# A change to a kernel

A Trainium2 kernel in raw Bass. Each change is traced through the code before it is run; then its result is given, and at the end why.

## The inputs

From the reference program:

~~~python
D_MODEL = 1024
BATCH = 1
SEQ = 1024
DEPTH = 1
CHUNK = 64
Q_BLOCK = 128
HEAD_DIM = D_MODEL // 16
NEG_INF = -1e30
H_A = 4
H_IDX = 4
D_IDX = HEAD_DIM // 2
TOPK_MAX = 256
H_B = 4
CONV_K = 4
H_C = 4
N_PREV_CHUNKS = 8
MAX_REL_PAST = 128
N_REL = CHUNK + MAX_REL_PAST
H_D = 4
DQ_D = HEAD_DIM // 2
W_A = H_A * HEAD_DIM
W_B = H_B * HEAD_DIM
W_C = H_C * HEAD_DIM
W_D = H_D * 2 * DQ_D
W_BRANCH = W_A
N_BRANCH = 4
COL_SIZES = (W_A, W_A, W_A, H_IDX * D_IDX, D_IDX, H_IDX,
             W_B, W_B, W_B, H_B, H_B, W_B,
             W_C, W_C, W_C,
             W_D, W_D, W_D)
C_IN = sum(COL_SIZES)
N_GROUPS = 4
EXPERTS_PER_GROUP = 8
N_EXPERTS = N_GROUPS * EXPERTS_PER_GROUP
TOP_K_INNER = 2
F_EXPERT = D_MODEL // 2
MOE_BLOCK = 128
kernel_name = 'hybrid_gated_dsa_mlstm_band_diffattn_hmoe'
_drawn_inputs = setup_inputs
def setup_inputs(seed: int = 0) -> dict:
    key = jax.random.key(seed)
    ks = jax.random.split(key, 24)
    f32 = jnp.float32
    nl = DEPTH
    def nrm(k, shape, scale):
        return jax.random.normal(k, shape, f32) * scale
    return {
        'x': nrm(ks[0], (BATCH, SEQ, D_MODEL), 1.0),
        'norm_mix_g': 1.0 + nrm(ks[1], (nl, D_MODEL), 0.01),
        'w_in': nrm(ks[2], (nl, D_MODEL, C_IN), D_MODEL ** -0.5),
        'conv_w': nrm(ks[3], (nl, CONV_K, 2 * W_B), CONV_K ** -0.5),
        'conv_b': nrm(ks[4], (nl, 2 * W_B), 0.01),
        'mlstm_i_bias': nrm(ks[5], (nl, H_B), 0.1),
        'mlstm_f_bias': jnp.linspace(3.0, 6.0, H_B, dtype=f32)[None, :] + nrm(ks[6], (nl, H_B), 0.1),
        'mlstm_norm_g': 1.0 + nrm(ks[7], (nl, W_B), 0.01),
        'relpos_bias': nrm(ks[8], (nl, H_C, N_REL), 0.1),
        'diff_lambda': nrm(ks[9], (nl, 4, DQ_D), 0.1),
        'diff_norm_g': 1.0 + nrm(ks[10], (nl, W_D), 0.01),
        'w_branch': nrm(ks[11], (nl, N_BRANCH, W_BRANCH, D_MODEL), W_BRANCH ** -0.5),
        'w_gate': nrm(ks[12], (nl, D_MODEL, N_BRANCH * D_MODEL), D_MODEL ** -0.5),
        'w_out': nrm(ks[13], (nl, D_MODEL, D_MODEL), (N_BRANCH * D_MODEL) ** -0.5),
        'norm_ffn_g': 1.0 + nrm(ks[14], (nl, D_MODEL), 0.01),
        'router_group_w': nrm(ks[15], (nl, D_MODEL, N_GROUPS), D_MODEL ** -0.5),
        'router_group_b': nrm(ks[16], (nl, N_GROUPS), 0.01),
        'router_expert_w': nrm(ks[17], (nl, D_MODEL, N_EXPERTS), D_MODEL ** -0.5),
        'router_expert_b': nrm(ks[18], (nl, N_EXPERTS), 0.01),
        'expert_w1': nrm(ks[19], (nl, N_EXPERTS, D_MODEL, F_EXPERT), D_MODEL ** -0.5),
        'expert_w3': nrm(ks[20], (nl, N_EXPERTS, D_MODEL, F_EXPERT), D_MODEL ** -0.5),
        'expert_w2': nrm(ks[21], (nl, N_EXPERTS, F_EXPERT, D_MODEL), F_EXPERT ** -0.5),
        'final_norm_g': 1.0 + nrm(ks[22], (D_MODEL,), 0.01),
    }
def setup_inputs(seed=0):
    import zlib
    import numpy as np
    out = dict(_drawn_inputs(seed))
    spreads = {}
    factors = {'norm_mix_g': 2.824,
     'conv_b': 27.349,
     'mlstm_i_bias': 64.0,
     'mlstm_norm_g': 45.869,
     'relpos_bias': 8.0,
     'diff_lambda': 4.0,
     'diff_norm_g': 27.688,
     'router_group_b': 31.801,
     'router_expert_b': 11.526,
     'final_norm_g': 31.862,
     'norm_ffn_g': 5.579}
    for name, (base, spread) in spreads.items():
        noise = np.random.default_rng([zlib.crc32(name.encode()), seed]).standard_normal(out[name].shape)
        drawn = base * np.exp(spread * noise) if base else spread * noise
        out[name] = jnp.asarray(drawn.astype(out[name].dtype))
    for name, factor in factors.items():
        out[name] = (out[name] * factor).astype(out[name].dtype)
    return out
~~~

## The kernel

This version passes the check below. Parts that the changes do not touch are left out, as marked.

~~~python
from contextlib import ExitStack
import concourse.bass as bass
from concourse import mybir
F32 = mybir.dt.float32
F32R = mybir.dt.float32r
I32 = mybir.dt.int32
U32 = mybir.dt.uint32
ALU = mybir.AluOpType
ACT = mybir.ActivationFunctionType
AX = mybir.AxisListType
P = 128
SEQ = 1024
DM = 1024
NT = SEQ // P
KC = DM // P
CH = 64
HD = 64
# ... lines 18 to 27 left out
NG, EG, NE = 4, 8, 32
FE = 512
FT = FE // P
CAP = 96
N_OV = (2 * SEQ - NE) // CAP
SLOTS = (NE + N_OV) * CAP
# ... lines 34 to 48 left out
    sem, count = chain
    def link(ins):
        count[0] += 1
        ins.then_inc(sem, 1)
        eng.wait_ge(sem, count[0])
    return link
def build(nc, a):
    ctx = ExitStack()
    with ctx:
        first = 16512
        ctx.enter_context(nc.sbuf_tensor("sbuf_room", [P, 207 * 256], F32))
        def sb(name, shape, at_kb, dt=F32):
            return nc.alloc_sbuf_tensor_at(name, shape, dt, offset=first + int(at_kb * KB))
        early = []
        def sem(name):
            return nc.alloc_semaphore(name=name)
# ... lines 65 to 70 left out
        s.sb, s.sem, s.dram = sb, sem, dram
        s.dve_chain, s.act_chain, s.pool_chain = ((sem(n), [0]) for n in ("dve_chain", "act_chain", "pool_chain"))
        s.psum = ctx.enter_context(nc.psum_tensor("psum", [P, 8, 512], F32))
# ... lines 74 to 100 left out
        def split_high(act, i):
            act.wait_ge(s.w_in[i % 2], 16 * (i // 2 + 1))
            nc.scalar.activation(s.w_hi[i % 2][:, :, :], s.w[i % 2][:, :, :], ACT.Copy).then_inc(s.w_high_done, 1)
# ... lines 104 to 121 left out
        s.h2_rows = dram("h2_rows", [SEQ, DM])
# ... lines 123 to 127 left out
        s.ys = dram("ys", [SLOTS, DM])
        s.y_stored = [sem(f"y_stored{i}") for i in range(2)]
        s.x_in = [sem(f"x_in{i}") for i in range(NT)]
        s.squared = sem("squared")
# ... lines 132 to 134 left out
        s.sem = early_sem
        project(nc, a, s)
        attend(nc, a, s)
        s.sem = late_sem = sem
# ... lines 139 to 142 left out
        numbers = [handle.num for handle in fresh]
        def fresh_sem(name):
            return nc.alloc_semaphore(name=name, num=numbers.pop(0))
        s.x2 = [sb(f"x2_{t}", [P, DM], 32 + 4 * t) for t in range(NT)]
        s.gates = sb("gates", [P, 2, NT], 202)
        s.row_of = sb("row_of", [P, 2 * NT], 202.125, I32)
        s.tok_of = sb("tok_of", [CAP, NE + N_OV], 202.25, I32)
        s.ov_f = sb("ov_f", [1, 2, N_OV], 202.5)
        s.ov_i = sb("ov_i", [1, 2, N_OV], 202.75, I32)
        s.wa = [[sb(f"wa{j}_{q}", [P, 2, 2, FE], (0, 96)[j] + 8 * q) for q in range(4)] for j in range(2)]
        s.wd = [[sb(f"wd{j}_{q}", [P, 2, DM], 128 + 16 * j + 8 * q) for q in range(2)] for j in range(2)]
        s.wa_in = [[sem(f"wa_in{j}_{q}") for q in range(4)] for j in range(2)]
        s.wb_in = [[sem(f"wb_in{j}_{q}") for q in range(2)] for j in range(2)]
        def load_a(eng, e, j, q, done=None):
            eng.dma_start(s.wa[j][q][:, :, :, :], a["expert_up"][bass.ds(e, 1), q].rearrange("o p c m n -> (o p) c m n")
                          ).then_inc(s.wa_in[j][q] if done is None else done, 16)
        def load_b(eng, e, j, q, done=None):
            eng.dma_start(s.wd[j][q][:, :, :], a["expert_down"][bass.ds(e, 1), q].rearrange("o p f n -> (o p) f n")
                          ).then_inc(s.wb_in[j][q] if done is None else done, 16)
        s.load_a, s.load_b = load_a, load_b
        s.sem = fresh_sem
        mix(nc, a, s)
        route(nc, a, s)
        s.sem = late_sem
# ... lines 167 to 169 left out
def project(nc, a, s):
    sb, sem, psum = s.sb, s.sem, s.psum
    xs = sb("xs", [P, NT, DM], 64)
# ... lines 173 to 182 left out
    gain = sb("gain1", [P, DM], 187.25)
    rstd = sb("rstd", [P, NT], 205.125)
    ssq = sb("ssq", [P, NT], 205.25)
# ... lines 186 to 213 left out
    squared = s.squared
# ... lines 215 to 245 left out
    with nc.Block() as block:
# ... lines 247 to 297 left out
        def _(pool):
# ... lines 299 to 311 left out
            pool.tensor_copy(far[:, :, 511 + N_REL:768],
                             rel[:, :, N_REL - 1:N_REL].to_broadcast([P, NH, 768 - 511 - N_REL])).then_inc(far_ready, 1)
# ... lines 314 to 327 left out
        def _(act):
            link = chained(act, s.act_chain)
            def h_out(t):
                for q in range(2):
                    act.wait_ge(xT_ready, 2 * t + q + 1)
                    nc.scalar.activation(s.h_hi[:, 4 * q:4 * q + 4, t * P:(t + 1) * P],
                                         psum[:, (2 * t + q) % 4, :].rearrange("p (c n) -> p c n", n=P),
                                         ACT.Copy).then_inc(h_high, 1)
            def tok_out(t):
                act.wait_ge(tok_ready, t + 1)
                nc.scalar.activation(s.g12[:, t, :], psum[:, 4 + t % 4, W:GW], ACT.Copy)
                nc.scalar.activation(s.oB[:, t, :], psum[:, 4 + t % 4, 0:W], ACT.Copy).then_inc(tok_taken, 1)
            act.wait_ge(eps_ready, 1)
            for t in range(NT + 4):
                if t < NT:
                    act.wait_ge(x_in[t], 16)
                    nc.scalar.activation(relu[t % 2][:, :], xs[:, t, :], ACT.Square,
                                         accum_out=ssq[:, t:t + 1]).then_inc(squared, 1)
                    act.wait_ge(squared, t + 1)
                    nc.scalar.activation(rstd[:, t:t + 1], ssq[:, t:t + 1], ACT.Sqrt, bias=eps[:, 0:1],
                                         scale=1.0 / DM).then_inc(root_ready, 1)
                if t == 1:
                    act.wait_ge(w12_in, 16)
                    for q in range(2):
                        nc.scalar.activation(w12_hi[:, 4 * q:4 * q + 4, :], w12[:, 4 * q:4 * q + 4, :],
                                             ACT.Copy).then_inc(w12_high, 1)
# ... lines 354 to 373 left out
            def v_high(c):
                act.wait_ge(wv_in, 16 * (c + 1))
                for q in range(4):
                    nc.scalar.activation(wv_hi[:, 2 * q:2 * q + 2, :], wv[:, 2 * q:2 * q + 2, :],
                                         ACT.Copy).then_inc(wv_high, 1)
            v_high(0)
            for n in range(4):
                s.after_tile(act, n // 2)
                nc.scalar.activation(idx_qk[:, n // 2, (n % 2) * 512:(n % 2 + 1) * 512], psum[:, n, :],
                                     ACT.Copy).then_inc(idx_proj_taken, 1)
            s.split_high(act, 2)
            n = 0
            for b in idx_blocks:
                for h in range(NH):
# ... lines 388 to 397 left out
                    if n % 3 == 2:
# ... lines 399 to 402 left out
                        nc.scalar.activation(s.v2[:, t, :], psum[:, t % 4, W:2 * W], ACT.Copy).then_inc(tok_taken, 1)
                    n += 1
            act.wait_ge(gate_cols, 1)
            nc.scalar.activation(s.a_tok[:, :, :], psum[:, 4, 0:NT * NH].rearrange("p (t h) -> p t h", h=NH),
                                 ACT.Copy).then_inc(gate_cols_taken, 1)
# ... lines 408 to 410 left out
            def tile_out(i):
                s.after_tile(act, i)
                bank = 4 + 2 * ((i + 1) % 2)
                if i in SPILLED:
                    dst = tile_buf[i % 2][:, :]
                    if i >= T_QC + 2:
                        act.wait_ge(tile_stored[i % 2], 16 * ((i - T_QC) // 2))
                else:
                    dst = tile_home(i)
                    if i == T_QD:
                        act.wait_ge(conv_done, 4)
                nc.scalar.activation(dst, psum[:, bank:bank + 2, :].rearrange("p a b -> p (a b)"),
                                     ACT.Copy).then_inc(proj_taken, 1)
# ... lines 424 to 428 left out
            def v_out(t):
# ... lines 430 to 432 left out
                nc.scalar.activation(v_buf[t % 2][:, :], psum[:, t % 4, :], ACT.Copy).then_inc(tok_taken, 1)
# ... lines 434 to 442 left out
            for n in range(NT // 2):
                act.wait_ge(prep_ready, n + 2)
                nc.scalar.activation(kt[:, 2 * n:2 * n + 2, :].rearrange("p t n -> p (t n)"),
                                     psum[:, n % 2, :], ACT.Copy).then_inc(prep_taken, 1)
            act.wait_ge(b_arg, 1)
            nc.scalar.activation(decay[:, :, :, :], decay[:, :, :, :], ACT.Exp).then_inc(prep_taken, 1)
            for i in range(T_QC, NTT):
# ... lines 450 to 453 left out
                if b == NT:
                    act.wait_ge(squares_summed, 1)
                    nc.scalar.activation(ms[:, :], ms[:, :], ACT.Sqrt, bias=eps[:, 0:1],
                                         scale=1.0 / HD).then_inc(roots, 1)
# ... lines 458 to 843 left out
def attend(nc, a, s):
    sb, sem, psum = s.sb, s.sem, s.psum
# ... lines 846 to 884 left out
    def before(u, of):
        mine = set(of(u))
# ... lines 887 to 920 left out
    with nc.Block() as block:
        @block.sync
        def _(sp):
            def bring(kind, done):
# ... lines 925 to 928 left out
                dst = s.v1 if kind == "C" else s.v2
                sp.dma_start(dst[:, :, :].rearrange("p t n -> p (t n)"), s.spill[n, :, 4 * SEQ:6 * SEQ]
                             ).then_inc(done, 16)
            for k in range(2 * NGT):
# ... lines 933 to 938 left out
                if k in range(16, 30, 2):
                    at = NE + (k - 16) // 2 * N_OV // 7
                    sp.wait_ge(zeros_ready, 1)
                    sp.dma_start(s.ys[at * CAP:(at + N_OV // 7) * CAP, :].rearrange("(b p) n -> p b n", p=CAP),
                                 zeros[:, :].unsqueeze(1).to_broadcast([CAP, N_OV // 7, DM])).then_inc(zeros_stored, 16)
# ... lines 944 to 978 left out
        def _(act):
            link = chained(act, s.act_chain)
            def gate_store(k):
# ... lines 982 to 984 left out
                nc.scalar.activation(gate_out[k % 2][:, :], psum[:, 7, :], ACT.Copy).then_inc(gate_taken, 1)
            at, m = 0, 0
            for u in range(NU + 1):
# ... lines 988 to 997 left out
                def diff_exp(r):
                    nc.scalar.activation(pbuf[bufs(u)[r]][:, 0:wd], slot_cols(r, wd), ACT.Exp,
                                         bias=stat[:, u % 4, 2 + r:3 + r], scale=DI ** -0.5,
                                         accum_out=sums[:, b % 2, h, r:r + 1]).then_inc(exp_done, 1)
                if kind == "D":
                    diff_exp(0)
                elif kind:
                    buf = pbuf[bufs(u)[0]][:, 0:wd]
                    nc.scalar.activation(buf, buf, ACT.Exp, bias=stat[:, u % 4, 0:1], scale=-1.0,
                                         accum_out=sums[:, b % 2, h, 0:1]).then_inc(exp_done, 1)
                if u == NB + 6:
                    act.wait_ge(squares_summed, 1)
                    act.wait_ge(aneg_ready, 1)
                    nc.scalar.activation(ms[:, :], ms[:, :], ACT.Sqrt, bias=eps[:, 0:1],
                                         scale=1.0 / HD).then_inc(roots, 1)
                while u and at < len(groups) and (isinstance(groups[at][0], str) or groups[at][0] < u):
# ... lines 1014 to 1016 left out
                    if isinstance(what, str):
                        c, t0 = g0 % 2, g0 // 2 * 4
                        dst = k_of[what][:, c, t0 * P:(t0 + 4) * P]
                    else:
                        dst = pt[m % 4][:, 0:ng * P]
# ... lines 1022 to 1024 left out
                    nc.scalar.activation(dst, src, ACT.Copy).then_inc(pt_copied, 1)
# ... lines 1026 to 1033 left out
                if u == NU - 2:
                    act.wait_ge(mix_in, 64)
                    nc.scalar.activation(s.wb_hi[0][:, :, :, :], s.wb[0][:, :, :, :], ACT.Copy).then_inc(wb_split, 1)
        @block.vector
        def _(dve):
# ... lines 1039 to 1048 left out
            for u in range(NU + 3):
# ... lines 1050 to 1109 left out
                elif u == NB + 9:
                    yy = q_of["D"][:, :, :].rearrange("p c (t n) -> p c t n", n=P)
                    nc.vector.tensor_tensor(yy, yy, gainD[:, :].rearrange("p (c n) -> p c n", c=2).unsqueeze(2)
                                            .to_broadcast([P, 2, NT, P]), ALU.mult).then_inc(y_ready, 1)
# ... lines 1114 to 1229 left out
def mix(nc, a, s):
    sb, sem, psum = s.sb, s.sem, s.psum
# ... lines 1232 to 1252 left out
    def out_part(t, h, k):
        toks, cols = slice(t * P, (t + 1) * P), slice(h * 512, (h + 1) * 512)
        for i, (x, w) in enumerate(((mix_hi, s.w_out_hi), (mix_hi, s.w_out_lo), (mix_lo, s.w_out_hi))):
# ... lines 1256 to 1261 left out
    with nc.Block() as block:
        @block.sync
        def _(sp):
# ... lines 1265 to 1284 left out
            for t in range(NT):
                sp.wait_ge(up_ready, 4 * KC - 3 + t // 2)
                sp.dma_start(s.x2[t][:, :], a["x"][t * P:(t + 1) * P, :]).then_inc(s.x_in[t], 16)
        @block.tensor
        def _(pe):
            for c, (d, m) in enumerate(steps):
# ... lines 1291 to 1296 left out
                for h in range(2):
                    cols = slice(h * 512, (h + 1) * 512)
                    for k in range(2):
                        if d == 0:
                            pe.wait_ge(y_low, pieces.index((n, k, h)) + 1)
                        for r, (w, x) in enumerate(((w_h, y_hi[n]), (w_h, y_lo[n]), (w_l, y_hi[n]))):
# ... lines 1303 to 1314 left out
        def _(act):
            def high_b(d):
                if d >= 2:
                    act.wait_ge(wb_in[d % 2], 16 * (d // 2))
                nc.scalar.activation(wb_hi[d % 2][:, :, :, :], wb[d % 2][:, :, :, :], ACT.Copy).then_inc(wb_high, 1)
            def high_mix(d):
                act.wait_ge(mixed, d + 1)
                nc.scalar.activation(mix_hi[:, d, :], mixT[:, d, :], ACT.Copy).then_inc(mix_high, 1)
            def high_w(n):
                h, k = halves[n]
                act.wait_ge(up_ready, 4 * KC - 3 + min(n, 3))
                cols = slice(h * 512, (h + 1) * 512)
                nc.scalar.activation(s.w_out_hi[:, k:k + 2, cols], w_out[:, k:k + 2, cols], ACT.Copy).then_inc(w_high, 1)
            for n, k, h in pieces:
                cols = slice(h * 512, (h + 1) * 512)
                nc.scalar.activation(y_hi[n][:, k, cols], raw[n][:, k, cols], ACT.Copy).then_inc(y_high, 1)
            high_b(1)
            for c, (d, m) in enumerate(steps):
# ... lines 1333 to 1344 left out
        def _(dve):
# ... lines 1346 to 1354 left out
            def low_w(n):
                h, k = halves[n]
                dve.wait_ge(w_high, n + 1)
                cols = slice(h * 512, (h + 1) * 512)
                nc.vector.tensor_tensor(s.w_out_lo[:, k:k + 2, cols], w_out[:, k:k + 2, cols],
                                        s.w_out_hi[:, k:k + 2, cols].bitcast(F32), ALU.subtract).then_inc(w_low, 1)
            for i, (n, k, h) in enumerate(pieces):
                cols = slice(h * 512, (h + 1) * 512)
# ... lines 1363 to 1366 left out
            for c, (d, m) in enumerate(steps):
# ... lines 1368 to 1388 left out
def route(nc, a, s):
    sb, sem, psum = s.sb, s.sem, s.psum
    NBLK = NE + N_OV
    gain = sb("gain2", [P, DM], 160)
    h2 = [sb(f"h2_{i}", [P, DM], 164 + 4 * i) for i in range(2)]
    h2T = [sb(f"h2T{i}", [P, KC, P], 192 + 4 * i) for i in range(2)]
    rw = sb("rw", [P, KC, NG + NE], 200)
    rb = sb("rb", [P, NG + NE], 201.25)
    ssq, rms = sb("ssq2", [P, NT], 201.5), sb("rms2", [P, NT], 201.5625)
    eps = sb("eps4", [P, 1], 201.625)
    MORE = (SEQ - 1) // CAP
    hot_b = sb("hot_b", [P, 2 * NT, NBLK], 160)
    hot_c = sb("hot_c", [P, 2 * NT, CAP], 164)
    triu, ones = sb("triu", [P, P], 172), sb("ones", [P, P], 172.5)
    iota_e = sb("iota_e", [P, NE], 173)
    iota_r = sb("iota_r", [P, NE], 173.125)
    iota_c = sb("iota_c", [P, CAP], 173.25)
    iota_b = sb("iota_b", [P, NBLK], 173.75)
    tok_id = sb("tok_id", [P, NT], 174)
    steps_of = sb("steps_of", [P, MORE], 174.0625)
# ... lines 1409 to 1412 left out
    e1, t1, t2 = (sb(f"r_{n}", [P, NE], 177.25 + 0.125 * k) for k, n in enumerate(["e1", "t1", "t2"]))
# ... lines 1414 to 1419 left out
    iota_j = sb("iota_j", [1, N_OV, NE], 184)
    cmpj = sb("cmpj", [1, N_OV, NE], 187)
    picked = sb("r_picked", [P, 2, NT, NE], 190)
    rw_in, gain_in = sem("rw_in"), sem("gain_in")
    out_ready, x2_ready, summed, rooted = sem("out_ready"), sem("x2_ready"), sem("summed4"), sem("rooted")
# ... lines 1425 to 1429 left out
    hot_ready, hot_used = sem("hot_ready"), sem("hot_used")
    lg_taken = sem("lg_taken")
    with nc.Block() as block:
# ... lines 1433 to 1449 left out
        def _(pool):
# ... lines 1451 to 1460 left out
            pool.iota(iota_b[:, :], pattern=[[1, NBLK]], base=0, channel_multiplier=0, **exact)
            pool.iota(iota_j[:, :, :], pattern=[[1, N_OV], [0, NE]], base=0, channel_multiplier=0, **exact)
# ... lines 1463 to 1465 left out
        def _(act):
            for t in range(NT):
                act.wait_ge(const_ready, 4)
                act.wait_ge(summed, t + 1)
                nc.scalar.activation(rms[:, t:t + 1], ssq[:, t:t + 1], ACT.Sqrt, bias=eps[:, 0:1],
                                     scale=1.0 / DM).then_inc(rooted, 1)
                for h in range(2):
# ... lines 1473 to 1475 left out
                    nc.scalar.activation(h2T[t % 2][:, 4 * h:4 * h + 4, :].rearrange("p c n -> p (c n)"),
                                         psum[:, 4 + h, :], ACT.Copy).then_inc(h2T_taken, 1)
# ... lines 1478 to 1482 left out
        def _(dve):
            link = chained(dve, s.dve_chain)
            dve.wait_ge(gain_in, 16)
            def norm(t):
                dve.wait_ge(out_ready, t + 1)
                dve.wait_ge(s.x_in[t], 32)
                x2 = s.x2[t][:, :]
                link(nc.vector.tensor_tensor(x2, psum[:, 2 * (t % 2):2 * (t % 2) + 2, :]
                                             .rearrange("p a b -> p (a b)"), x2, ALU.add))
                nc.vector.engine_nop().then_inc(x2_ready, 1)
# ... lines 1493 to 1495 left out
                nc.vector.tensor_tensor_reduce(out=h2[t % 2][:, :], in0=x2, in1=x2, scale=1.0, scalar=0.0,
                                               op0=ALU.mult, op1=ALU.add, accum_out=ssq[:, t:t + 1]
                                               ).then_inc(summed, 1)
                dve.wait_ge(rooted, t + 1)
                link(nc.vector.reciprocal(rms[:, t:t + 1], rms[:, t:t + 1]))
                nc.vector.scalar_tensor_tensor(out=h2[t % 2][:, :], in0=x2, scalar=rms[:, t:t + 1], in1=gain[:, :],
                                               op0=ALU.mult, op1=ALU.mult).then_inc(h2_ready, 1)
            def first_max(out, x, top, n, m):
                link(nc.vector.tensor_reduce(out=top, in_=x, axis=AX.X, op=ALU.max))
                link(nc.vector.tensor_tensor(t2[:, 0:n], x, top.to_broadcast([P, n]), ALU.is_equal))
                link(nc.vector.tensor_tensor(t2[:, 0:n], t2[:, 0:n], iota_r[:, 0:n], ALU.mult))
                link(nc.vector.tensor_reduce(out=m, in_=t2[:, 0:n], axis=AX.X, op=ALU.max))
                link(nc.vector.tensor_tensor(out, t2[:, 0:n], m.to_broadcast([P, n]), ALU.is_equal))
            def choose(t):
                def col(k):
# ... lines 1511 to 1518 left out
                first_max(og[:, :], lgg, col(0), NG, col(1))
                ins = nc.vector.tensor_tensor(g_d[:, t, :], lgg, col(0).to_broadcast([P, NG]), ALU.subtract)
# ... lines 1521 to 1523 left out
                link(nc.vector.tensor_tensor(e1[:, :].rearrange("p (g e) -> p g e", g=NG),
                                             lge.rearrange("p (g e) -> p g e", g=NG),
                                             og[:, :].unsqueeze(2).to_broadcast([P, NG, EG]), ALU.add))
                first_max(hot[:, 0, t, :], e1[:, :], col(3), NE, col(1))
                link(nc.vector.scalar_tensor_tensor(out=e1[:, :], in0=hot[:, 0, t, :], scalar=-2e30, in1=e1[:, :],
                                                    op0=ALU.mult, op1=ALU.add))
                first_max(hot[:, 1, t, :], e1[:, :], col(4), NE, col(1))
                ins = nc.vector.tensor_tensor(col(5), col(4), col(3), ALU.subtract)
# ... lines 1532 to 1540 left out
                for k in range(2):
                    link(nc.vector.tensor_tensor(t1[:, :], hot[:, k, t, :], iota_e[:, :], ALU.mult))
                    link(nc.vector.tensor_reduce(out=asg[:, 1, k, t:t + 1], in_=t1[:, :], axis=AX.X, op=ALU.add))
# ... lines 1544 to 1549 left out
            link(nc.vector.tensor_reduce(out=v[:, 2, :], in_=g_e[:, :, :], axis=AX.X, op=ALU.add))
# ... lines 1551 to 1553 left out
            link(nc.vector.tensor_tensor(s.gates[:, 0, :], v[:, 7, :], v[:, 2, :], ALU.mult))
            link(nc.vector.tensor_tensor(s.gates[:, 1, :], s.gates[:, 0, :], v[:, 6, :], ALU.mult))
# ... lines 1556 to 1558 left out
            link(nc.vector.tensor_tensor(many[:, :, :], cnt[:, 0, :].unsqueeze(2).to_broadcast([P, NE, MORE]),
                                         steps_of[:, :].unsqueeze(1).to_broadcast([P, NE, MORE]), ALU.is_gt))
            link(nc.vector.tensor_reduce(out=cnt[:, 1, :], in_=many[:, :, :], axis=AX.X, op=ALU.add))
# ... lines 1562 to 1564 left out
            for r, table in ((0, pos), (2, cnt[:, 1, :].unsqueeze(1).to_broadcast([P, NT, NE]))):
# ... lines 1566 to 1568 left out
                link(nc.vector.tensor_reduce(out=asg[:, r, :, :].rearrange("p k t -> p (k t)"),
                                             in_=picked[:, :, :, :].rearrange("p k t e -> p (k t) e"), axis=AX.X,
# ... lines 1571 to 1574 left out
            link(nc.vector.tensor_tensor(some, line(0).unsqueeze(2).to_broadcast([P, 2 * NT, MORE]),
                                         steps_of[:, :].unsqueeze(1).to_broadcast([P, 2 * NT, MORE]), ALU.is_ge))
            link(nc.vector.tensor_reduce(out=line(3), in_=some, axis=AX.X, op=ALU.add))
# ... lines 1578 to 1584 left out
            link(nc.vector.tensor_tensor(line(5), line(5), line(1), ALU.add))
            for k in range(2):
                dve.wait_ge(h2_stored[k], 16 * NT // 2)
            for k in range(2):
                mine = slice(k * NT, (k + 1) * NT)
                nc.vector.tensor_tensor(hot_c[:, mine, :], iota_c[:, :].unsqueeze(1).to_broadcast([P, NT, CAP]),
                                        line(4)[:, mine].unsqueeze(2).to_broadcast([P, NT, CAP]), ALU.is_equal)
                link(nc.vector.tensor_tensor(hot_b[:, mine, :], iota_b[:, :].unsqueeze(1).to_broadcast([P, NT, NBLK]),
                                             line(5)[:, mine].unsqueeze(2).to_broadcast([P, NT, NBLK]), ALU.is_equal))
                nc.vector.tensor_tensor(hot_b[:, mine, :], hot_b[:, mine, :],
                                        tok_id[:, :].unsqueeze(2).to_broadcast([P, NT, NBLK]), ALU.mult
                                        ).then_inc(hot_ready, 1)
            link(nc.vector.scalar_tensor_tensor(out=line(7), in0=line(5), scalar=float(CAP), in1=line(4),
                                                op0=ALU.mult, op1=ALU.add))
            link(nc.vector.tensor_copy(s.row_of[:, :], line(7)))
            dve.wait_ge(hot_used, 1)
            link(nc.vector.tensor_copy(s.tok_of[:, :], psum[0:CAP, 5, 0:NBLK]))
            ends = cnt[0:1, 3, :].unsqueeze(1).to_broadcast([1, N_OV, NE])
            link(nc.vector.tensor_tensor(cmpj[:, :, :], iota_j[:, :, :], ends, ALU.is_ge))
            link(nc.vector.tensor_reduce(out=s.ov_f[:, 0, :], in_=cmpj[:, :, :], axis=AX.X, op=ALU.add))
            link(nc.vector.tensor_copy(s.ov_f[:, 1, :], cnt[0:1, 3, NE - 1:NE].to_broadcast([1, N_OV])))
            link(nc.vector.tensor_scalar(s.ov_f[:, 0, :], s.ov_f[:, 0, :], float(NE - 1), None, ALU.min))
            link(nc.vector.tensor_copy(s.ov_i[:, :, :], s.ov_f[:, :, :]))
        @block.tensor
        def _(pe):
# ... lines 1610 to 1642 left out
            nc.tensor.matmul(pe_pos, ones[:, :], cum[:, :, :].rearrange("p t e -> p (t e)"), start=False, stop=True)
            nc.tensor.matmul(psum[:, 7, NT * NE:NT * NE + NE], ones[:, :], tot[:, :], start=True,
                             stop=True).then_inc(counted, 1)
            for q in range(2 * NT):
                if q % NT == 0:
                    pe.wait_ge(hot_ready, q // NT + 1)
                ins = nc.tensor.matmul(psum[0:CAP, 5, 0:NBLK], hot_c[:, q, :], hot_b[:, q, :], start=(q == 0),
                                       stop=(q == 2 * NT - 1))
            ins.then_inc(hot_used, 1)
def experts(nc, a, s):
    sb, sem, psum = s.sb, s.sem, s.psum
    wa, wb = s.wa, s.wd
    wa_lo = [[sb(f"wa_lo{j}_{q}", [P, 2, 2, FE], (0, 96)[j] + 8 * q, F32R) for q in range(4)] for j in range(2)]
    wb_lo = [[sb(f"wb_lo{j}_{q}", [P, 2, DM], 128 + 16 * j + 8 * q, F32R) for q in range(2)] for j in range(2)]
    w_hi = [sb(f"w_hi{i}", [P, 2048], 160 + 8 * i, F32R) for i in range(4)]
    xg = [sb(f"xg{i}", [CAP, DM], 64 + 4 * i) for i in range(2)]
# ... lines 1659 to 1663 left out
    yo = [sb(f"yo{i}", [CAP, DM], 88 + 4 * i) for i in range(2)]
# ... lines 1665 to 1671 left out
    hT_ready, hT_high, hT_low, y_taken = sem("hT_ready"), sem("hT_high"), sem("hT_low"), sem("y_taken")
    y_stored = s.y_stored
    ov = {n: sem("ov_" + n) for n in ("go", "idx", "rows", "weights", "xT", "xT_taken", "up", "glu", "half",
                                      "hid", "hT", "hT_taken", "y", "y_taken", "stored")}
# ... lines 1676 to 1698 left out
    def y_banks():
        return psum[0:CAP, Y:Y + 2, :]
# ... lines 1701 to 1708 left out
    def overflow(eng, body):
        blocks = eng.value_load(s.ov_i[0:1, 1, 0:1], min_val=0, max_val=N_OV)
        with eng.If(blocks > 0):
            with eng.Fori(0, N_OV) as b:
                body(b)
    def expert_of(eng, b):
        return eng.value_load(s.ov_i[0:1, 0, bass.ds(b, 1)], min_val=0, max_val=NE - 1)
    with nc.Block() as block:
        @block.sync
        def _(sp):
# ... lines 1719 to 1734 left out
            def body(b):
                sp.wait_ge(ov["go"], b + 1)
                e = expert_of(sp, b)
                for q in range(4):
                    s.load_a(sp, e, 0, q, ov["weights"])
                for q in range(2):
                    s.load_b(sp, e, 0, q, ov["weights"])
            overflow(sp, body)
        @block.gpsimd
        def _(pool):
            def rows(j, done):
                pool.indirect_dma_start(xg[j][:, :], None, s.h2_rows,
                                        bass.IndirectOffsetOnAxis(ap=idx[j][:, 0:1].bitcast(U32), axis=0)
                                        ).then_inc(done, 16)
            def body(i, j, start, last):
# ... lines 1750 to 1752 left out
                pool.tensor_copy(idx[j][:, :], s.tok_of[:, bass.ds(i * 2 + j, 1)]).then_inc(idx_set, 1)
# ... lines 1754 to 1758 left out
            pool.sem_inc(ov["go"], 1)
            def body(b):
                pool.tensor_copy(idx[0][:, :], s.tok_of[:, bass.ds(b + NE, 1)]).then_inc(ov["idx"], 1)
                pool.wait_ge(ov["idx"], b + 1)
                pool.sem_inc(idx_seen, 1)
                rows(0, ov["rows"])
                pool.wait_ge(ov["stored"], b * 16 + 16)
                pool.sem_inc(ov["go"], 1)
            overflow(pool, body)
        @block.tensor
        def _(pe):
# ... lines 1770 to 1779 left out
            def down(i, j, first):
                pe.wait_ge(hT_low, i * 2 + (j + 1))
                if not first:
                    pe.wait_ge(y_taken, i * 2 + j)
# ... lines 1784 to 1812 left out
            pe.wait_ge(y_taken, NE)
            def body(b):
                pe.wait_ge(ov["rows"], b * 16 + 16)
                x_transposes(0).then_inc(ov["xT"], 1)
                pe.wait_ge(ov["xT_taken"], b + 1)
                pe.wait_ge(ov["weights"], b * 96 + 96)
# ... lines 1819 to 1822 left out
                ins.then_inc(ov["up"], 1)
                pe.wait_ge(ov["hid"], b + 1)
                h_transposes().then_inc(ov["hT"], 1)
                pe.wait_ge(ov["hT_taken"], b + 1)
# ... lines 1827 to 1831 left out
                ins.then_inc(ov["y"], 1)
            overflow(pe, body)
        @block.scalar
        def _(act):
            def high_a(i, j, q, used=None):
# ... lines 1837 to 1840 left out
                nc.scalar.activation(hi_a(j, q).rearrange("p c m n -> p (c m n)"),
                                     wa[j][q][:, :, :, :].rearrange("p c m n -> p (c m n)"),
                                     ACT.Copy).then_inc(a_high, 1)
            def high_b(i, j, q, used):
# ... lines 1845 to 1847 left out
                nc.scalar.activation(hi_b(j, q).rearrange("p f n -> p (f n)"),
                                     wb[j][q][:, :, :].rearrange("p f n -> p (f n)"), ACT.Copy).then_inc(b_high, 1)
            def x_high(i, j, first):
                act.wait_ge(xT_ready, i * 2 + (j + 1))
                if not first:
                    act.wait_ge(a_used, i * 8 + (4 * j - 4))
                nc.scalar.activation(x_flat(xT_hi[j]), x_banks(), ACT.Copy).then_inc(xT_high, 1)
            def y_out(i, j, first):
                act.wait_ge(b_used, i * 4 + (2 * j + 2))
                if not first:
                    act.wait_ge(y_stored[j], i * 16)
                nc.scalar.activation(yo[j][:, :], y_banks().rearrange("p a b -> p (a b)"), ACT.Copy).then_inc(y_taken, 1)
                act.wait_ge(y_taken, i * 2 + (j + 1))
                act.dma_start(s.ys[bass.ds((i * 2 + j) * CAP, CAP), :], yo[j][:, :]).then_inc(y_stored[j], 16)
            def body(i, j, start, last):
                early = isinstance(i, int) and i == 0
                late = isinstance(i, int) and i == NE // 2 - 1
                if start:
                    x_high(0, 0, True)
# ... lines 1867 to 1884 left out
                nc.scalar.activation(h_flat(hT_hi), h_bank(), ACT.Copy).then_inc(hT_high, 1)
# ... lines 1886 to 1894 left out
            def body(b):
                act.wait_ge(ov["xT"], b + 1)
                nc.scalar.activation(x_flat(xT_ov), x_banks(), ACT.Copy).then_inc(ov["xT_taken"], 1)
                act.wait_ge(ov["up"], b + 1)
                nc.scalar.activation(act_[:, :], psum[0:CAP, UP, :], ACT.Sigmoid).then_inc(ov["glu"], 1)
                act.wait_ge(ov["hT"], b + 1)
                nc.scalar.activation(h_flat(hT_ov), h_bank(), ACT.Copy).then_inc(ov["hT_taken"], 1)
                act.wait_ge(ov["y"], b + 1)
                nc.scalar.activation(yo[0][:, :], y_banks().rearrange("p a b -> p (a b)"),
                                     ACT.Copy).then_inc(ov["y_taken"], 1)
                act.wait_ge(ov["y_taken"], b + 1)
                act.dma_start(s.ys[bass.ds((b + NE) * CAP, CAP), :], yo[0][:, :]).then_inc(ov["stored"], 16)
            overflow(act, body)
        @block.vector
        def _(dve):
            def glu(half, value):
                nc.vector.tensor_tensor(act_[:, :], psum[0:CAP, UP, :], act_[:, :], ALU.mult).then_inc(half, 1)
# ... lines 1912 to 1954 left out
            def body(b):
                dve.wait_ge(ov["glu"], b + 1)
                glu(ov["half"], b + 1).then_inc(ov["hid"], 1)
            overflow(dve, body)
def combine(nc, a, s):
    sb, sem = s.sb, s.sem
    ya = [sb(f"ya{i}", [P, DM], 96 + 4 * i) for i in range(NT)]
    yb = [sb(f"yb{i}", [P, DM], 128 + 4 * i) for i in range(NT)]
    fg = sb("fg", [P, DM], 160)
    junk = sb("junk6", [P, DM], 164)
    ssq, rms, eps = sb("ssq6", [P, NT], 200), sb("rms6", [P, NT], 200.0625), sb("eps6", [P, 1], 200.125)
    fg_in, eps_set = sem("fg_in"), sem("eps_set")
    squared = s.squared
    y_in = [sem(f"y_in{t}") for t in range(NT)]
    stored = s.x_in
    summed, rooted, final = sem("summed6"), sem("rooted6"), sem("final")
    with nc.Block() as block:
        @block.sync
        def _(sp):
            sp.dma_start(fg[:, :], a["g_final"].partition_broadcast(P)).then_inc(fg_in, 16)
            for t in range(NT):
                sp.wait_ge(final, t + 1)
                sp.dma_start(a["out"][t * P:(t + 1) * P, :], ya[t][:, :]).then_inc(stored[t], 16)
            for t in range(NT):
                sp.wait_ge(stored[t], 48)
        @block.gpsimd
        def _(pool):
            pool.memset(eps[:, :], EPS).then_inc(eps_set, 1)
            for t in range(NT):
                for k, dst in enumerate((ya, yb)):
                    col = k * NT + t
                    pool.indirect_dma_start(dst[t][:, :], None, s.ys,
                                            bass.IndirectOffsetOnAxis(ap=s.row_of[:, col:col + 1].bitcast(U32), axis=0)
                                            ).then_inc(y_in[t], 16)
        @block.scalar
        def _(act):
            act.wait_ge(eps_set, 1)
            for t in range(NT):
# ... lines 1993 to 2000 stand in the diff
        @block.vector
        def _(dve):
            link = chained(dve, s.dve_chain)
            dve.wait_ge(fg_in, 16)
            def finish(t):
                dve.wait_ge(rooted, t + 1)
                link(nc.vector.reciprocal(rms[:, t:t + 1], rms[:, t:t + 1]))
                nc.vector.scalar_tensor_tensor(out=ya[t][:, :], in0=s.x2[t][:, :], scalar=rms[:, t:t + 1], in1=fg[:, :],
                                               op0=ALU.mult, op1=ALU.mult).then_inc(final, 1)
            for t in range(NT):
                x2 = s.x2[t][:, :]
                dve.wait_ge(y_in[t], 32)
                link(nc.vector.scalar_tensor_tensor(out=x2, in0=ya[t][:, :], scalar=s.gates[:, 0, t:t + 1], in1=x2,
                                                    op0=ALU.mult, op1=ALU.add))
                link(nc.vector.scalar_tensor_tensor(out=x2, in0=yb[t][:, :], scalar=s.gates[:, 1, t:t + 1], in1=x2,
                                                    op0=ALU.mult, op1=ALU.add))
                nc.vector.engine_nop().then_inc(summed, 1)
                if t:
                    finish(t - 1)
            finish(NT - 1)
def laid_out(i):
    import numpy as np
    w = i["w_in"][0].reshape(KC, P, -1)
    sizes = dict(qa=256, ka=256, va=256, qi=128, ki=32, wi=4, qb=256, kb=256, vb=256, ib=4, fb=4, ob=256,
                 qc=256, kc=256, vc=256, qd=256, kd=256, vd=256)
    col, at = {}, 0
    for n, z in sizes.items():
        col[n] = w[:, :, at:at + z]
        at += z
    def cat(*names):
        return np.concatenate([col[n] for n in names], axis=2).transpose(1, 0, 2)
    tiles = cat("qi", "ki", "ki", "ki", "ki", "qb", "kb", "qc", "kc", "qa", "ka", "qd", "kd")
    out = {
        "x": i["x"][0],
        "g_mix": i["norm_mix_g"][0],
        "if_bias": np.stack([i["mlstm_i_bias"][0], i["mlstm_f_bias"][0]], axis=1),
        "conv": np.concatenate([i["conv_w"][0], i["conv_b"]], axis=0).reshape(5, 4, P).transpose(2, 1, 0),
# ... lines 2038 to 2045 left out
        "w_router": np.concatenate([i["router_group_w"][0], i["router_expert_w"][0]], axis=1)
        .reshape(KC, P, NG + NE).transpose(1, 0, 2),
        "b_router": np.concatenate([i["router_group_b"][0], i["router_expert_b"][0]]),
        "expert_up": np.stack([i[n][0].reshape(NE, 4, 2, P, FE) for n in ("expert_w1", "expert_w3")],
                              axis=4).transpose(0, 1, 3, 2, 4, 5),
        "expert_down": i["expert_w2"][0].reshape(NE, 2, 2, P, DM).transpose(0, 1, 3, 2, 4),
# ... lines 2052 to 2057 left out
def kernel(**inputs):
# ... lines 2059 to 2066 left out
    aps["out"] = nc.dram_tensor("out", (SEQ, DM), F32, kind="ExternalOutput").ap()
    build(nc, aps)
    r = run_bass_kernel_spmd(nc, [arrays], core_ids=[0])
    return r.results[0]["out"].reshape(1, SEQ, DM)
~~~

## The check

Each version is built for the chip and then run in the instruction-level simulator with its race detector on. The run must end, and the outputs must be finite and agree with the reference within bounds. A version can fail by a data race, a semaphore race, a deadlock, NaN or inf, wrong values, a read of memory that it has not written, or a refusal by the build. The simulator fills memory that was never written with NaN and refuses most reads of bytes that still belong to an earlier tile.

## Change 1, to the kernel above

~~~diff
--- before.py
+++ after.py
@@ -1993,8 +1993,7 @@
                 act.wait_ge(summed, t + 1)
                 if t:
                     act.wait_ge(rooted, t)
-                nc.scalar.activation(junk[:, :], s.x2[t][:, :], ACT.Square,
-                                     accum_out=ssq[:, t:t + 1]).then_inc(squared, 1)
+                nc.scalar.activation(junk[:, :], s.x2[t][:, :], ACT.Copy, scale=s.gates[:, 0, t:t + 1]).then_inc(squared, 1)
                 act.wait_ge(squared, NT + t + 1)
                 nc.scalar.activation(rms[:, t:t + 1], ssq[:, t:t + 1], ACT.Sqrt, bias=eps[:, 0:1],
                                      scale=1.0 / DM).then_inc(rooted, 1)
~~~

### Trace

1. The diff has one hunk, in `combine`, ScalarE loop over `t`. The `ACT.Square` over `s.x2[t]` with `accum_out=ssq[:, t:t + 1]` becomes `ACT.Copy` over `s.x2[t]` with `scale=s.gates[:, 0, t:t + 1]` and no accumulator output. Output `junk` [128, 1024] at 164 KB and the increment of `squared` stay. Touched: `junk`, `s.x2[t]`, `s.gates` at 202 KB (a new reader), `ssq` at 200 KB (a lost writer).

2. Who writes `ssq` now? In `combine`, `ssq` is `sb("ssq6", [P, NT], 200)`, 8 floats, 32 bytes per partition. The printed lines of `combine` naming it are the allocation, the removed `accum_out`, and the following `nc.scalar.activation(rms[:, t:t + 1], ssq[:, t:t + 1], ACT.Sqrt, ...)`. The vector block writes `x2`, `rms` and `ya`; the pool block writes `eps`, `ya`, `yb`; sync writes `fg`. The diff's context line 1993 `act.wait_ge(summed, t + 1)` and the `rooted` wait write nothing. All lines of `combine` are printed, so no writer of `ssq6` remains.

3. What do those bytes hold? Offset 200 KB is also `rw = sb("rw", [P, KC, NG + NE], 200)` in `route`: 8 * 36 * 4 = 1152 bytes, 200 to 201.125 KB. `rw` is the router weight, loaded in `route` under `rw_in`. So the 32 bytes at 200 KB were written physically: chunk 0, columns 0 to 7, that is `router_group_w` (4) and the first 4 of `router_expert_w`, unless `experts` overlays them.

4. Does `experts` overlay 200 KB? `w_hi` runs 160 + 8*4 = 192 KB. `wa` at 96 reaches 128, `wd` reaches 160. Some allocations of `experts` are left out (1659 to 1663, 1665 to 1671), so they may lie at 192 to 202. What the bytes hold at the end is therefore either the router weights or expert scratch.

5. Is the read refused as unwritten or belonging to another tile? Allocation is `nc.alloc_sbuf_tensor_at` at a fixed offset inside `sbuf_room`; the kernel overlays many names at the same bytes on purpose, for instance `wa_lo` over `wa` at the same offsets, with F32R views. Reads under one name of bytes written under another do occur: `wb` written and `wb_lo` share bytes. With manual addresses the bytes are not NaN, since `rw` wrote them. A refusal by owner remains possible: `ssq6` is a name under which nothing was ever written, and `rw` is the earlier tensor. No printed line tells whether the simulator tracks ownership for these raw placements.

6. What values follow if the read goes through? The sqrt argument is `ssq / 1024 + eps`. Router weights are normal with scale 1/32, so `ssq / 1024` is about ±3e-5. Group columns have both signs over 128 partitions. EPS is left out; a usual size would be 1e-6 to 1e-5, below 3e-5, making the argument negative in roughly half the partitions. Sqrt of a negative is NaN. If the bytes are expert scratch with both signs, the same holds; if non-negative, the result is finite and wrong. The true ssq/1024 is order 1 or more, so no case agrees with the reference.

7. Is the new operand legal? `scale=s.gates[:, 0, t:t + 1]` is a [128, 1] F32 pointer scale in SBUF; the Trainium skill's ScalarE page allows scale as a per-partition pointer. `gates` at 202 KB is 2 * 8 * 4 = 64 bytes, to 202.0625, before `row_of` at 202.125. It is written in `route` by chained vector instructions, and the block boundary plus `act.wait_ge(summed, t + 1)` comes after vector reads of it. That access closes.

8. Counts: `squared` still rises by one per trip; for t = 0 the wait is NT + 1 = 9, t = 3 gives 12, t = 7 gives 16. `rooted` t + 1 likewise. No hang. Ordering of `ssq`'s read against the old writer: separate Blocks, with `rw` long landed before router matmuls read it. `junk` is written once per trip and read by nobody, with the `squared` and `rooted` waits between trips. No new race appears.

9. Ranking: the certain fault is the Sqrt reading `ssq6` with no writer. It is met at t = 0. The bytes belong to an earlier tile, and by the check's rule most reads of bytes that still hold another tile's data are refused at the read, so this one likely is, before any arithmetic produces NaN or a wrong comparison. NaN from a negative root is the nearest alternative, wrong values the next. The forecast is failure at that first Sqrt as a stale read.

Verdict before the run: it reads memory that it has not written, or goes out of bounds (chance of passing: 2 in 100).

### Result

The version read memory that it had not written, or went out of bounds.

~~~text
RuntimeError: Attempt to read data for sbuf tensor ssq6_13319 (id: 239) accessed memory that's potentially conflicting with
  - rw_10421 (line 61, 
~~~

## Trying a fix

Steps 2, 3 and 9 found it: `ssq6_13319` (id 239) is the writerless `ssq`, and `rw_10421` the router weight under it. Line 61 is the allocation inside `sb`; the message is cut there. The repair must supply the sums; ScalarE keeps the existing ordering.

~~~diff
--- before.py
+++ after.py
@@ -1994,6 +1994,9 @@
                 if t:
                     act.wait_ge(rooted, t)
+                nc.scalar.activation(junk[:, :], s.x2[t][:, :], ACT.Square,
+                                     accum_out=ssq[:, t:t + 1]).then_inc(squared, 1)
+                act.wait_ge(squared, NT + 2 * t + 1)
                 nc.scalar.activation(junk[:, :], s.x2[t][:, :], ACT.Copy, scale=s.gates[:, 0, t:t + 1]).then_inc(squared, 1)
-                act.wait_ge(squared, NT + t + 1)
+                act.wait_ge(squared, NT + 2 * t + 2)
                 nc.scalar.activation(rms[:, t:t + 1], ssq[:, t:t + 1], ACT.Sqrt, bias=eps[:, 0:1],
                                      scale=1.0 / DM).then_inc(rooted, 1)
~~~

The `Square` writes each `ssq` column before `Sqrt` reads it, and the scaled `Copy` still leaves its result in `junk`. `squared` enters at 8 and now rises twice per trip: waits are 9 and 10 at t = 0, 23 and 24 at t = 7. The first wait also separates the two writes of `junk`. The remaining risk is a left-out use of `squared`, which is unlikely to follow `combine`. Chance of passing: 95 in 100.

The patched version passed the check.

The run confirms that the patch gives `ssq` its sums and that the new counts of `squared` hold; the patched version was not run on a chip. It cures the fault. The gated `Copy` stays, but no longer replaces the `Square`: each trip has one more activation and one more wait, and no printed line reads `junk`. Whether the wait between the two writes of `junk` is needed was not tested alone.

## Why change 1 failed

The deciding rule is printed with the check: most reads of bytes that still belong to an earlier tile are refused. The run confirms that it covers these fixed placements, where an allocation under a new name does not make old bytes its own. Before the change, the `accum_out` of the `ACT.Square` wrote each column first, and the wait on `squared` put that write before the Sqrt.

A chip would be harmed too. By the code, the root would be taken of leftover bytes rather than the sum of squares of `x2`, and `finish` multiplies every output row by the reciprocal of that root. Which wrong values come out is not run.

The trace in hindsight. Steps 2, 3 and 9 decided it and hold: the lost writer, the earlier owner of the bytes, and the refusal before any arithmetic.

Step 5 goes too far where it says "No printed line tells whether the simulator tracks ownership for these raw placements": the check's text says, for every version, that most reads of bytes still belonging to an earlier tile are refused, and step 9 uses exactly that. Its "Reads under one name of bytes written under another do occur" is unsupported: shared offsets of `wb` and `wb_lo` show overlay, not such a read.

Step 4 left the owner open over left-out allocations of `experts`; the message names `rw`, and it is cut after that name, so a further tensor on those bytes is not ruled out. Step 6 rested on a guessed EPS, and its NaN was never reached.

To carry over. When an edit swaps an instruction's form and loses an output, such as `accum_out`, search for every later read of that output and for another writer of it. At hand-placed offsets, also look up which earlier tensor held those bytes.
